# A change to a kernel

A Trainium2 kernel in raw Bass. Each change is traced through the code before it is run; then its result is given, and at the end why.

## The inputs

From the reference program:

~~~python
D_MODEL = 2048
BATCH = 1
SEQ = 256
DEPTH = 1
DEC_BATCH = 8
DEC_SEQ = 4
PAST_LEN = 1024
PAGE_SIZE = 128
MLSTM_HEADS = 8
MLSTM_DH = 128
MLSTM_W = MLSTM_HEADS * MLSTM_DH
MLSTM_CHUNK = 64
MOBA_HEADS = 8
MOBA_DH = 128
MOBA_W = MOBA_HEADS * MOBA_DH
MOBA_BLOCK = 256
MOBA_TOPK = 3
MOBA_QCHUNK = 32
N_MEM = 256
XATTN_HEADS = 4
XATTN_DH = 128
XATTN_W = XATTN_HEADS * XATTN_DH
D_FF = -(-8 * D_MODEL // (3 * 256)) * 256
NORM_EPS = 1e-6
IN_SPLITS = (MLSTM_W, MLSTM_W, MLSTM_W, MLSTM_W, 2 * MLSTM_HEADS, MOBA_W, MOBA_W, MOBA_W, D_MODEL, D_MODEL)
IN_WIDTH = sum(IN_SPLITS)
IN_OFFSETS = tuple(sum(IN_SPLITS[:i + 1]) for i in range(len(IN_SPLITS) - 1))
kernel_name = 'hybrid_mlstm_moba_xattn_decode_step'
~~~

The reference program's inputs, by name, type and shape:

~~~text
x_prompt: float32 [1, 256, 2048]
x_sample: float32 [8, 4, 2048]
cache_k: float32 [1, 80, 128, 8, 128]
cache_v: float32 [1, 80, 128, 8, 128]
cache_mem_k: float32 [1, 8, 256, 4, 128]
cache_mem_v: float32 [1, 8, 256, 4, 128]
state_C: float32 [1, 8, 8, 128, 128]
state_n: float32 [1, 8, 8, 128]
state_m: float32 [1, 8, 8]
page_table: int32 [8, 8]
mem_prompt: float32 [1, 256, 2048]
norm_mix: float32 [1, 2048]
w_in: float32 [1, 2048, 11280]
b_if: float32 [1, 16]
mh_gain: float32 [1, 1024]
w_proj_m: float32 [1, 1024, 2048]
w_proj_a: float32 [1, 1024, 2048]
w_out: float32 [1, 2048, 2048]
norm_xattn: float32 [1, 2048]
norm_mem: float32 [1, 2048]
w_xq: float32 [1, 2048, 512]
w_xk: float32 [1, 2048, 512]
w_xv: float32 [1, 2048, 512]
w_xo: float32 [1, 512, 2048]
norm_ffn: float32 [1, 2048]
w_ffn_gate: float32 [1, 2048, 5632]
w_ffn_up: float32 [1, 2048, 5632]
w_ffn_down: float32 [1, 5632, 2048]
norm_final: float32 [2048]
~~~

## The kernel

This version passes the check below. Parts that the changes do not touch are left out, as marked.

~~~python
import numpy as np
import concourse.bass as bass
from concourse import mybir
from contextlib import ExitStack
F32 = mybir.dt.float32
F32R = mybir.dt.float32r
I32 = mybir.dt.int32
ACT = mybir.ActivationFunctionType
ALU = mybir.AluOpType
AX = mybir.AxisListType.X
ds = bass.ds
P = 128
D = 2048
KT = D // P
TP, NB, TS = 256, 8, 4
NS = NB * TS
NT = TP + NS
H, DH = 8, 128
XH = 4
FF = 5632
PAGES, PAST = 8, 1024
BLOCKS = 4
# ... lines 23 to 25 left out
OWN = NS - TS
NEG = -1e30
EPS = 1e-6
SCALE = float(DH) ** -0.5
W_IF = 4 * H * DH
W_QA = W_IF + 2 * H
W_GM = W_QA + 3 * H * DH
W_GA = W_GM + D
SLOTS = 3
GROUPS = P // NS
UNIT = KT * 256
CONST = dict(ident=128, cadd=384, cdist=384, sadd=32, tri=128, tris=32, lastp=128, lasts=32,
             bmask=8, lastm=8, slopes=8, rank=4)
CW = sum(CONST.values())
def constants():
    at = np.arange(P)
# ... lines 42 to 68 left out
    own = np.arange(TS)[None]
    dec[:, PAST + OWN:PAST + NS] = np.where(own <= t[:, None], -slope[h][:, None] * (t[:, None] - own), NEG)
    return blob, np.tile(dec, (GROUPS, 1))
class Phase:
    def __init__(self, plan, iters, units, convs, tiles, slots=range(10 ** 3)):
# ... lines 74 to 85 left out
    def slot(self, u):
        return self.slots[u]
    def landed(self, i, u):
        s = self.slots[u]
        mine = 16 * sum(d for v, (d, r) in enumerate(self.units) if self.slots[v] == s and v <= u)
        return i * self.loads_per[s] + (self.loads0[s] + mine)
    def reads(self, i, u, n=0):
        s = self.slots[u]
        mine = sum(r for v, (d, r) in enumerate(self.units) if self.slots[v] == s and v < u)
        return i * self.reads_per[s] + (self.reads0[s] + mine + n)
    def conv(self, i, c):
        return i * self.convs + (self.conv0 + c)
    def half(self, c):
        return (self.conv0 + c) % 2
    def bank(self, t):
        return (self.tile0 + t) % 2
    def evacs(self, i, t):
        return i * (self.tiles // 2) + (self.tile0 + t) // 2
def wait(eng, sem, value):
    if not (isinstance(value, int) and value <= 0):
        eng.wait_ge(sem, value)
def hold(eng, sem, value):
    if not (isinstance(value, int) and value <= 0):
        eng.wait_ge(sem, value)
        eng.nop(nofuse=True)
class Chain:
    def __init__(self, eng, sem):
        self.eng, self.sem, self.base, self.k, self.i, self.per = eng, sem, 0, 0, 0, 0
    def loop(self, i, per):
        if isinstance(self.i, int) and self.i == 0 and self.per == 0:
            self.base += self.k
        self.i, self.per, self.k = i, per, 0
    def end(self, n):
# ... lines 119 to 121 left out
    def run(self, ins):
        ins.then_inc(self.sem, 1)
        self.k += 1
    def sync(self):
        self.eng.wait_ge(self.sem, self.i * self.per + (self.base + self.k))
def build(nc, a, o):
    N_PHYS = a["cache_k"].shape[1]
    plan = dict(loads=[0] * SLOTS, reads=[0] * SLOTS, convs=0, tiles=0)
    two = (1, 2)
    p_in = Phase(plan, 1, [(2, 1), (1, 1)], 0, 0)
# ... lines 132 to 141 stand in the diff
    p_xq = Phase(plan, 1, [two] * 2, 4, 4, (1, 2))
    p_xk = Phase(plan, 1, [(1, 1)] * 2, 0, 0, (0, 1))
    p_xv = Phase(plan, 1, [(1, 1)] * 2, 0, 0, (2, 0))
    p_xo = Phase(plan, 1, [two] * 2, 4, 0, (1, 2))
# ... lines 146 to 150 left out
    with ctx:
        arena_at = (nc.sbuf_base + 31) // 32 * 32
        top = [arena_at]
        def at(name, shape, offset, dt=F32):
            return nc.alloc_sbuf_tensor_at(name, shape, dt, offset=offset)
        def put(name, shape, dt=F32):
            off = top[0]
            n = 4 * int(np.prod(shape[1:]))
            top[0] = off + (n + 31) // 32 * 32
            assert top[0] <= nc.sbuf_usable_end, (name, top[0])
            return at(name, shape, off, dt)
        def sem(name):
            return ctx.enter_context(nc.semaphore(name))
# ... lines 164 to 173 stand in the diff
        gains = put("gains", [P, 88])
        bif = put("b_if", [16, 1])
        K = {}
        off = 0
        for name, w in CONST.items():
            K[name] = blob[:, off:off + w]
            off += w
        ident = K["ident"]
        free0 = top[0]
        hmh, hml = put("hm_hi", [P, H, NT], F32R), put("hm_lo", [P, H, NT], F32R)
        ha0 = top[0]
        hah, hal = put("ha_hi", [P, H, NT], F32R), put("ha_lo", [P, H, NT], F32R)
        s0 = top[0]
# ... lines 187 to 189 left out
        top[0] = free0
        first_scratch = norm_scratch(0, ("sq", "tmp", "ms", "r", "u"))
        top[0] = ha0
# ... lines 193 to 216 left out
        top[0] = s0
        qs, ks = put("a_qs", [P, H, NS]), put("a_ks", [P, H, NS])
        Vs = put("a_Vs", [NS, H, P])
# ... lines 220 to 224 left out
        dtab = put("d_table", [P, PAST + OWN + NS])
        ptab = put("d_pages", [1, NB * PAGES], I32)
# ... lines 227 to 244 stand in the diff
        later_scratch = norm_scratch(1, ("sq", "tmp"))
        top[0] = free0
        mxh, mxl = put("c_mem_hi", [P, KT, MEM], F32R), put("c_mem_lo", [P, KT, MEM], F32R)
        later_scratch += norm_scratch(1, ("ms", "r", "u"))
        assert top[0] <= s0
        top[0] = s0
# ... lines 251 to 253 left out
        top[0] = free0
# ... lines 255 to 262 left out
        top[0] = behind
# ... lines 264 to 266 left out
        top[0] = free0
# ... lines 268 to 270 left out
        top[0] = xn_at
# ... lines 272 to 275 left out
        B = [ctx.enter_context(nc.psum_tensor(f"bank{b}", [P, 512], F32)) for b in range(8)]
        G = B[0:2]
# ... lines 278 to 280 left out
        def sems(prefix, names):
            return [sem(prefix + n) for n in names.split()]
        const_in, ones_set, params_in, outs = sems("", "const_in ones_set params_in small_outputs_stored")
        landed = [sem(f"raw_landed{s}") for s in range(SLOTS)]
        slot_read = [sem(f"slot_read{s}") for s in range(SLOTS)]
        hi_ready, gemm_done = sems("", "hi_ready gemm_done")
        evac_done = [sem(f"evac_done{b}") for b in range(2)]
        tp_done, tp_even, tp_odd, gains_t, gains_set = sems("", "tp_done tp_even_copied tp_odd_copied gains_transposed gains_set")
# ... lines 289 to 300 left out
        (a_s1, a_x, a_p, a_pn, a_ptr, a_ptc, a_pv, a_tmp, a_hi, a_lo, a_ktr, a_kc, a_vtr, a_vc, a_ks, a_vs, a_vcp) = sems(
            "a_", "scores x_ready p_ready p_scaled p_transposed pt_copied pv tmp_ready h_hi h_lo k_transposed k_copied "
            "v_transposed v_copied k_stored v_stored v_sample_copied")
        (d_tab, d_pg, d_q, d_tr, d_ss, d_kta, d_ktd, d_sc, d_sm, d_p, d_pn, d_ptr, d_ptc, d_pv, d_va, d_ht, d_h,
# ... lines 305 to 311 stand in the diff
        c_s, c_x, c_p, c_pn, c_ptr, c_ptc = range(1, 7)
        c_sx, c_sp, c_spn, c_spt, c_spc = range(1, 6)
        f_a, f_hi, f_lo = sems("f_", "a_ready hi lo")
        y_gain, y_x, y_t, y_ev, y_sq, y_ms, y_ln, y_r, y_dve, y_act, y_out = sems("y_",
            "gain_in tile_ready tile_transposed tile_copied tile_squared ms_ready ln_ready r_ready rows_by_dve rows_by_act stored")
        block = ctx.enter_context(nc.Block())
        w_in = a["w_in"].rearrange("l (t p) n -> p (l t) n", p=P)
        def src256(s, j):
            return raw[s][:].rearrange("p (k c) -> p k c", c=256)[:, :, j * P:(j + 1) * P]
        def like(half, src):
            k, c = src.shape[1:]
            return half[:].rearrange("p k c -> p (k c)")[:, 0:k * c].rearrange("p (k c) -> p k c", c=c)
        def tok3(bank):
# ... lines 325 to 331 stand in the diff
            def load(ph, i, u, dst, src):
                s = ph.slot(u)
                hold(sp, slot_read[s], ph.reads(i, u))
                sp.dma_start(dst, src).then_inc(landed[s], 16)
            def full(ph, u):
                return raw[ph.slot(u)][:].rearrange("p (k c) -> p k c", c=256)
# ... lines 338 to 361 left out
            with sp.Fori(0, 4) as i:
                mo_(i)
            sp.wait_ge(a_s1, 1)
# ... lines 365 to 394 stand in the diff
            wo_loads(0)
            mp = a["mem_prompt"].rearrange("b (t p) d -> (b t) p d", p=P)
            load(p_min, 0, 0, raw[2][:, 0:D], mp[0])
            sp.dma_start(raw[2][:, D:2 * D], mp[1]).then_inc(landed[2], 16)
# ... lines 399 to 428 left out
        def _(gp):
# ... lines 430 to 440 left out
            def update(i):
# ... lines 442 to 446 left out
                hold(gp, m_cp, i + 1)
                gp.dma_start(cpo[:, ds(2 * i, 2), :], cP[:, :, 0:P]).then_inc(m_cps, 16)
                for hh in range(2):
# ... lines 450 to 455 stand in the diff
                load_c(i + 1)
            update(3)
            gp.wait_ge(m_no, 2)
            gp.dma_start(o["m_prompt"].rearrange("l b h -> (l b) h"), mt[P - 1:P, 1, :]).then_inc(outs, 16)
            gp.dma_start(o["m_sample"].rearrange("l b h -> (l b) h"), mt[TS - 1:NS:TS, 2, :]).then_inc(outs, 16)
            gp.dma_start(o["n_sample"].rearrange("l b h d -> (l b h) d"), noutS[:]).then_inc(outs, 16)
            gp.dma_start(o["n_prompt"].rearrange("l b h d -> (l b h) d"), noutP[:]).then_inc(outs, 16)
            def store_kv(i, ready, stored, st, op, os_):
                hold(gp, ready, i + 1)
                for t in range(2):
                    gp.dma_start(op[0, 0, t * P:(t + 1) * P, ds(2 * i, 2), :], st[:, t, :, :]).then_inc(stored, 16)
                gp.dma_start(os_.rearrange("l b t h d -> (l b t) h d")[:, ds(2 * i, 2), :], st[0:NS, 2, :, :]).then_inc(stored, 16)
            with gp.Fori(0, 4) as i:
# ... lines 469 to 474 stand in the diff
                    gp.dma_start(o[name][0, 0, t * P:(t + 1) * P].rearrange("t h d -> t (h d)"), st[:, t, :]).then_inc(c_out, 16)
            gp.wait_ge(gemm_done, p_dn[1].conv(0, 0))
            gp.dma_start(gbc[:], a["norm_final"].partition_broadcast(P)).then_inc(y_gain, 16)
            gp.wait_ge(c_out, 64)
            gp.wait_ge(m_c0s, 128)
# ... lines 480 to 484 left out
        def _(act):
            ac = Chain(act, ach)
            def hi(ph, i, u, c, src):
                act.wait_ge(landed[ph.slot(u)], ph.landed(i, u))
                wait(act, gemm_done, ph.conv(i, c - 1))
                nc.scalar.activation(like(wh[ph.half(c)], src), src, ACT.Copy).then_inc(hi_ready, 1)
# ... lines 491 to 595 left out
            def mo_evac(i, t):
# ... lines 597 to 599 left out
                scale = SCALE if u == 1 else 1.0
# ... lines 601 to 651 left out
            def k_copies(kts, tr_sem, ss_sem, mine, base, i, parity, copy, between=None):
                for n in range(parity, 16, 2):
                    act.wait_ge(tr_sem, i * 16 + (base + n + 1))
                    act.wait_ge(ss_sem, i * 16 + (base + n + 1))
                    copy(kts[n % 2][:], B[2 + n % 4][:].rearrange("p (h c) -> p h c", c=P)).then_inc(mine, 1)
                    if n == 4 and between:
# ... lines 658 to 701 stand in the diff
                act.wait_ge(tp_done, 9 + n + 1)
                t, k4 = n // 4, n % 4
                a_copy(memT[:, 4 * k4:4 * k4 + 4, t * P:(t + 1) * P], B[2 + n % 4][:].rearrange("p (k c) -> p k c", c=P)).then_inc(tp_even, 1)
            with act.Fori(1, 3) as i:
# ... lines 706 to 831 left out
        def _(dve):
            dc = Chain(dve, dch)
            def lo(ph, i, u, c, src):
                dve.wait_ge(hi_ready, ph.conv(i, c + 1))
                nc.vector.tensor_tensor(like(wl[ph.half(c)], src), src, like(wh[ph.half(c)], src).bitcast(F32),
                                        ALU.subtract).then_inc(slot_read[ph.slot(u)], 1)
# ... lines 838 to 935 left out
                        dc.run(nc.vector.tensor_tensor_reduce(out=X[:, hh, 0:P], in0=A[:, 0:P], in1=K["cadd"][:, 0:P], scale=1.0,
                                                              scalar=NEG, op0=ALU.add, op1=ALU.max, accum_out=gm[:, 0, hh:hh + 1]))
                        dc.run(nc.vector.tensor_tensor_reduce(out=X[:, hh, P:384], in0=A[:, 0:TP], in1=K["cadd"][:, P:384], scale=1.0,
                                                              scalar=NEG, op0=ALU.add, op1=ALU.max, accum_out=gm[:, 1, hh:hh + 1]))
# ... lines 940 to 1055 left out
                        dc.run(nc.vector.scalar_tensor_tensor(pX[:, hh, :], K["cdist"], K["slopes"][:, ds(2 * p + hh, 1)], B[2 + hh][:, 0:384],
                                                              ALU.mult, ALU.add))
# ... lines 1058 to 1087 left out
            dc.end(4)
            def k_copies(kts, tr_sem, ss_sem, mine, base, i):
                for n in range(1, 16, 2):
# ... lines 1091 to 1129 stand in the diff
            dve.wait_ge(a_vcp, 4)
            dve.wait_ge(a_lo, 4)
            dve.wait_ge(d_tab, 16)
# ... lines 1133 to 1183 stand in the diff
            def wo_body(i, first):
                for j in range(4):
                    if j or not first:
                        lo(p_wo, i, j // 2, j, src256(p_wo.slot(j // 2), j % 2))
# ... lines 1188 to 1390 left out
        def _(pe):
            mm = nc.tensor.matmul
            def tile(ph, i, u, c, t, n=NT, x_sem=None, x0=0, x=None):
                s, half, bank = ph.slot(u), ph.half(c), ph.bank(t)
                rh, rl = x or (xh, xl)
                out = G[bank][:, 0:n]
                pe.wait_ge(hi_ready, ph.conv(i, c + 1))
                wait(pe, evac_done[bank], ph.evacs(i, t))
                for k in range(KT):
                    if x_sem and k % 4 == 0:
                        pe.wait_ge(x_sem, x0 + k // 4 + 1)
                    mm(out, wh[half][:, k, :], rh[:, k, 0:n], start=k == 0, stop=False)
                    mm(out, wh[half][:, k, :], rl[:, k, 0:n], start=False, stop=False)
                pe.wait_ge(slot_read[s], ph.reads(i, u, c % 2 + 1))
                for k in range(KT):
                    last = mm(out, wl[half][:, k, :], rh[:, k, 0:n], start=False, stop=k == KT - 1)
                last.then_inc(gemm_done, 1)
# ... lines 1408 to 1412 left out
            def one(out, lhsT, rhs, start=True, stop=True):
                return mm(out, lhsT, rhs, start=start, stop=stop)
            def tr(out, src):
                n = src.shape[0]
                return nc.tensor.transpose(out, src, ident[0:n, 0:n])
# ... lines 1418 to 1586 left out
            def k_scores(ph, i, count, kts, base, src, score, between=None):
                for n in range(17):
# ... lines 1589 to 1596 left out
                    if n:
                        pe.wait_ge((d_kta, d_ktd)[(n - 1) % 2], count * 8 + (base // 2 + (n - 1) // 2 + 1))
                        for m in range(4):
                            last = score(n - 1, m, kts[(n - 1) % 2][:, m, :])
                            if m == 0 and n % 8 == 0:
                                last.then_inc(slot_read[ph.slot((n - 1) // 8)], 1)
                        last.then_inc(d_ss, 1)
            pe.wait_ge(d_tab, 16)
            pe.wait_ge(a_vcp, 4)
# ... lines 1606 to 1689 stand in the diff
            for n in range(8):
                t, k4 = n // 4, n % 4
                if n >= 4:
                    pe.wait_ge((tp_even, tp_odd)[n % 2], (5, 4)[n % 2] + (n - 4) // 2 + 1)
# ... lines 1694 to 1864 left out
~~~

## The check

Each version is built for the chip and then run in the instruction-level simulator with its race detector on. The run must end, and the outputs must be finite and agree with the reference within bounds. A version can fail by a data race, a semaphore race, a deadlock, NaN or inf, wrong values, a read of memory that it has not written, or a refusal by the build. The simulator fills memory that was never written with NaN and refuses most reads of bytes that still belong to an earlier tile. The race detector takes semaphore waits and drains, with what follows from them, as order. Queue order serves between TensorE's matmuls and transposes, except in the row-tile case below; on another engine it does not order a compute instruction's write after an earlier compute instruction's read, whatever the distance. It also counts as data races, when nothing orders them, two engines on one PSUM bank and 32-partition quadrant, reads included; two matmuls from different row tiles of one tiling mode into one bank and quadrant; and two Pool instructions in which different Q7 cores both read or both write the same 16 partitions, the cores being counted from each operand's start partition. A wait on an engine's compute instruction covers its earlier compute instructions. Most reads of SBUF or PSUM bytes last written under another tensor's name are refused, padding included.

## Change 1, to the kernel above

~~~diff
--- before.py
+++ after.py
@@ -132,10 +132,9 @@
     p_gate = Phase(plan, 1, [(1, 1)], 1, 1, (2,))
     p_ml = Phase(plan, 4, [two] * 4, 8, 8)
     p_mo = Phase(plan, 4, [two] * 3, 6, 6)
-    p_d0 = Phase(plan, 1, [(4, 1)] * 2, 0, 0)
-    p_d = Phase(plan, NB - 1, [(4, 1)] * 4, 0, 0, (0, 1, 0, 2))
-    p_d8 = Phase(plan, 1, [(4, 1)] * 2, 0, 0, (0, 2))
-    p_mx = Phase(plan, 8, [two, two, (2, 2)], 6, 4)
+    ring_free = list(plan["reads"])
+    p_gm = Phase(plan, NB, [two], 4, 4, (0,))
+    p_ga = Phase(plan, 8, [two] * 2, 4, 4, (0, 1))
     p_wo = Phase(plan, 4, [two] * 2, 4, 4)
     p_min = Phase(plan, 1, [(2, 1)], 0, 0, (2,))
     p_mem = Phase(plan, 1, [two] * 4, 8, 8, (0, 1, 2, 0))
@@ -164,10 +163,12 @@
         raw = [put(f"raw{s}", [P, UNIT]) for s in range(SLOTS)]
         wh = [put(f"w_hi{s}", [P, KT, P], F32R) for s in range(2)]
         wl = [put(f"w_lo{s}", [P, KT, P], F32R) for s in range(2)]
+        xT_at = top[0]
         xT = put("xT", [P, KT, NT])
         xn_at = top[0]
         xh, xl = put("xn_hi", [P, KT, NT], F32R), put("xn_lo", [P, KT, NT], F32R)
         xn_end = top[0]
+        blob_at = top[0]
         blob = put("consts", [P, CW])
         ones = put("ones", [P, P])
         grow = put("gain_rows", [88, P])
@@ -227,18 +228,25 @@
         moba_end = top[0]
         top[0] = s0 + 4 * (2 * H * NS + H * P)
         KTb = [put(f"d_KT{n}", [P, 4, P]) for n in range(2)]
-        hsd = put("d_h", [P, H, NS])
         qpad = put("d_qpad", [P, H * (NS + TS)])
         gs, geq, pen = put("d_gate", [P, BLOCKS]), put("d_eq", [P, BLOCKS]), put("d_pen", [P, BLOCKS])
         dmn, dmx, dsum = put("d_min", [P, 1]), put("d_max", [P, 1]), put("d_sum", [P, 1])
+        dp_at = top[0]
         DP = put("d_P", [P, PAST + NS])
-        PT = put("d_PT", [P, PAGES + 1, P])
+        PT = at("d_PT", [P, PAGES, P], dp_at)
+        PTown = put("d_PT_own", [NS, P])
         hrow = put("d_hrow", [P, 2 * P])
+        hsd = put("d_h", [P, H, NS])
+        assert top[0] <= s0 + 4 * KT * NT
+        top[0] = s0 + 4 * KT * NT
+        pm_w = put("w_pm_raw", [P, H * 256])
         assert top[0] <= moba_end - 4 * (PAST + OWN + NS) - 4 * NB * PAGES
+        U = at("x_um", [P, KT, NT], xT_at)
+        sg = at("x_gates", [P, 2, NT], blob_at + 4 * CONST["ident"])
+        assert 2 * NT <= CONST["cadd"] + CONST["cdist"]
         top[0] = s0
-        U = put("x_u", [P, KT, NT])
-        sg = put("x_gates", [P, 4, NT])
-        ut = put("x_tmp", [P, 2, NT])
+        U2 = put("x_u", [P, KT, NT])
+        ut = put("x_tmp", [P, NT])
         top[0] = s0
         memT = put("c_memT", [P, KT, MEM])
         behind = top[0]
@@ -305,7 +313,10 @@
          d_hi, d_lo) = sems("d_", "table_in pages_in q_ready k_transposed scores_done k_copied_even k_copied_odd scores_of_batch "
             "exponents_ready p_ready p_scaled p_transposed pt_copied pv "
             "h_rows h_transposed h_ready h_hi h_lo")
-        x_p, x_pe, x_uhi, x_ulo = sems("x_", "products products_read u_hi u_lo")
+        x_u, x_uhi, x_ulo, x_out, x_back = sems("x_", "u_ready u_hi u_lo stored loaded_again")
+        kv_landed = [sem(f"pages_landed{r}") for r in range(4)]
+        kv_read = [sem(f"pages_read{r}") for r in range(4)]
+        pm_landed, pm_read = sems("pm_", "landed read")
         (c_kvt, c_kvc, c_out, c_step, c_pv, c_sc, c_st, c_rows, c_sstep, c_spv, c_ctx, c_chi, c_clo, c_xo) = sems("c_",
             "kv_transposed kv_copied kv_stored prompt_step_done pv s_scores_done s_h_rows s_h_transposed sample_step_done "
             "s_pv ctx_ready ctx_hi ctx_lo xo_added")
@@ -325,7 +336,14 @@
             return bank[:, 0:384].rearrange("p (r c) -> p r c", c=P)
         def xo_src(j):
             return raw[p_xo.slot(j // 2)][:].rearrange("p (k c) -> p k c", c=1024)[:, :, (j % 2) * 512:(j % 2) * 512 + 512]
+        def ring(r):
+            return raw[1 + r // 2][:, (r % 2) * 2 * H * DH:(r % 2 + 1) * 2 * H * DH]
+        def pm_src(j):
+            return pm_w[:].rearrange("p (k c) -> p k c", c=256)[:, :, j * P:(j + 1) * P]
+        def pa_src(j):
+            return src256(p_ga.slot(1), j)[:, 0:H]
         gate_src = raw[2][:, 0:KT * P].rearrange("p (k c) -> p k c", c=P)
+        x_rows = nc.dram_tensor("x_transposed", [P, KT, NT], F32, kind="Internal").ap()
         @block.sync
         def _(sp):
             sp.dma_start(blob[:], a["blob"]).then_inc(const_in, 16)
@@ -365,30 +383,48 @@
             sp.dma_start(dtab[:], a["dec"]).then_inc(d_tab, 16)
             sp.dma_start(ptab[:], a["page_table"].rearrange("b n -> (b n)").unsqueeze(0)).then_inc(d_pg, 16)
             sp.wait_ge(d_pg, 16)
-            def pages(ph, i, u, b, first, cache):
-                s = ph.slot(u)
-                hold(sp, slot_read[s], ph.reads(i, u))
-                for n in range(4):
-                    page = sp.value_load(ptab[0:1, ds(b * PAGES + (first + n), 1)], min_val=0, max_val=N_PHYS - 1)
-                    sp.dma_start(raw[s][:, n * H * DH:(n + 1) * H * DH],
-                                 cache[0, ds(page, 1)].rearrange("a t h d -> (a t) (h d)")).then_inc(landed[s], 16)
-            for u in range(2):
-                pages(p_d0, 0, u, 0, 4 * u, a["cache_k"])
-            with sp.Fori(1, NB) as b:
-                for u in range(2):
-                    pages(p_d, b - 1, u, b, 4 * u, a["cache_k"])
-                for u in range(2):
-                    pages(p_d, b - 1, 2 + u, b - 1, 4 * u, a["cache_v"])
-            for u in range(2):
-                pages(p_d8, 0, u, NB - 1, 4 * u, a["cache_v"])
             def wt(name):
                 return a[name].rearrange("l (t p) n -> p (l t) n", p=P)
             w_pm, w_pa, w_out = wt("w_proj_m"), wt("w_proj_a"), wt("w_out")
-            with sp.Fori(0, 8) as i:
-                load(p_mx, i, 0, full(p_mx, 0), w_in[:, :, ds(i * 256 + W_GM, 256)])
-                load(p_mx, i, 1, full(p_mx, 1), w_in[:, :, ds(i * 256 + W_GA, 256)])
-                load(p_mx, i, 2, full(p_mx, 2)[:, 0:8], w_pm[:, :, ds(i * 256, 256)])
-                sp.dma_start(full(p_mx, 2)[:, 8:16], w_pa[:, :, ds(i * 256, 256)]).then_inc(landed[p_mx.slot(2)], 16)
+            def gm_load(b):
+                load(p_gm, b, 0, full(p_gm, 0), w_in[:, :, ds(b * 256 + W_GM, 256)])
+            def pm_load(b):
+                hold(sp, pm_read, b * 2)
+                sp.dma_start(pm_w[:].rearrange("p (k c) -> p k c", c=256), w_pm[:, :, ds(b * 256, 256)]).then_inc(pm_landed, 16)
+            def pages(b, r, cache, read_before):
+                hold(sp, kv_read[r], read_before)
+                for n in range(2):
+                    page = sp.value_load(ptab[0:1, ds(b * PAGES + (2 * r + n), 1)], min_val=0, max_val=N_PHYS - 1)
+                    sp.dma_start(ring(r)[:, n * H * DH:(n + 1) * H * DH],
+                                 cache[0, ds(page, 1)].rearrange("a t h d -> (a t) (h d)")).then_inc(kv_landed[r], 16)
+            gm_load(0)
+            for r in range(4):
+                sp.wait_ge(slot_read[1 + r // 2], ring_free[1 + r // 2])
+                pages(0, r, a["cache_k"], 0)
+            sp.wait_ge(a_lo, 4)
+            sp.wait_ge(a_ks, 16 * 12)
+            sp.wait_ge(a_vs, 16 * 12)
+            pm_load(0)
+            with sp.Fori(0, NB - 1) as b:
+                gm_load(b + 1)
+                for r in range(4):
+                    pages(b, r, a["cache_v"], b * 2 + 1)
+                pm_load(b + 1)
+                for r in range(4):
+                    pages(b + 1, r, a["cache_k"], b * 2 + 2)
+            def ga_load(i):
+                load(p_ga, i, 0, full(p_ga, 0), w_in[:, :, ds(i * 256 + W_GA, 256)])
+            def pa_load(i):
+                load(p_ga, i, 1, full(p_ga, 1)[:, 0:H], w_pa[:, :, ds(i * 256, 256)])
+            ga_load(0)
+            for r in range(4):
+                pages(NB - 1, r, a["cache_v"], 2 * NB - 1)
+            for r in range(4):
+                sp.wait_ge(kv_read[r], 2 * NB)
+            pa_load(0)
+            with sp.Fori(1, 8) as i:
+                ga_load(i)
+                pa_load(i)
             def wo_loads(i):
                 for u in range(2):
                     load(p_wo, i, u, full(p_wo, u), w_out[:, :, ds(i * 512 + u * 256, 256)])
@@ -450,6 +486,9 @@
                     hold(gp, m_cadd, 2 * i + hh + 1)
                     gp.dma_start(co[:, ds(2 * i + hh, 1), :, :].rearrange("k h b v -> k (h b) v"), C0[:, hh, :, :]).then_inc(m_c0s, 16)
             load_c(0)
+            gp.wait_ge(tp_even, 5)
+            gp.wait_ge(tp_odd, 4)
+            gp.dma_start(x_rows, xT[:]).then_inc(x_out, 16)
             with gp.Fori(0, 3) as i:
                 update(i)
                 hold(gp, m_c0s, 32 * i + 32)
@@ -469,6 +508,9 @@
                 store_kv(i, a_vc, a_vs, vst, o["v_prompt"], o["v_sample"])
                 nc.gpsimd.tensor_copy(Vs[:, ds(2 * i, 2), :], vst[0:NS, 2, :, :]).then_inc(a_vcp, 1)
                 store_kv(i, a_kc, a_ks, kst, o["k_prompt"], o["k_sample"])
+            with gp.Fori(0, 8) as i:
+                hold(gp, x_u, i * 2 + 2)
+                gp.dma_start(xT[:, ds(i * 2, 2), :], x_rows[:, ds(i * 2, 2), :]).then_inc(x_back, 16)
             gp.wait_ge(c_kvc, 4)
             for st, name in ((mVt, "mem_v_prompt"), (mKt, "mem_k_prompt")):
                 for t in range(2):
@@ -658,44 +700,58 @@
                         between()
             def a_copy(dst, src):
                 return nc.scalar.activation(dst, src, ACT.Copy)
-            def d_batch(b, k, v):
-                def pt_copy():
-                    act.wait_ge(d_ptr, b)
-                    a_copy(PT[0:NS, PAGES, :], B[7][0:NS, 0:P])
-                    for q in range(2):
-                        last = a_copy(PT[:, 4 * q:4 * q + 4, :], B[q][:].rearrange("p (n c) -> p n c", c=P))
-                    last.then_inc(d_ptc, 1)
-                if k:
-                    k_copies(KTb, d_tr, d_ss, d_kta, 0, b, 0, a_copy, pt_copy if v else None)
-                    act.wait_ge(d_sm, b + 1)
-                    nc.scalar.activation(DP[:], DP[:], ACT.Exp, bias=dmx[:], accum_out=dsum[:]).then_inc(d_p, 1)
-                else:
-                    pt_copy()
-                if v:
-                    act.wait_ge(d_pv, b)
-                    a_copy(hrow[:], B[2][:, 0:2 * P]).then_inc(d_va, 1)
-            d_batch(0, True, False)
+            def gate_evac(ph, i, t):
+                act.wait_ge(gemm_done, ph.conv(i, t + 1))
+                nc.scalar.activation(sg[:, t, :], G[ph.bank(t)][:, 0:NT], ACT.Exp, scale=-1.0).then_inc(evac_done[ph.bank(t)], 1)
+            def pm_hi(b, j):
+                act.wait_ge(pm_landed, b * 16 + 16)
+                wait(act, gemm_done, p_gm.conv(b, 1 + j))
+                nc.scalar.activation(like(wh[p_gm.half(2 + j)], pm_src(j)), pm_src(j), ACT.Copy).then_inc(hi_ready, 1)
+            def rows_out(b):
+                act.wait_ge(d_pv, b)
+                a_copy(hrow[:], B[4][:, 0:2 * P]).then_inc(d_va, 1)
+            def d_batch(b, first):
+                for j in range(2):
+                    hi(p_gm, b, 0, j, src256(p_gm.slot(0), j))
+                if not first:
+                    rows_out(b)
+                for n in range(0, 16, 2):
+                    act.wait_ge(d_tr, b * 16 + (n + 1))
+                    act.wait_ge(d_ss, b * 16 + (n + 1))
+                    a_copy(KTb[0][:], B[2][:].rearrange("p (h c) -> p h c", c=P)).then_inc(d_kta, 1)
+                gate_evac(p_gm, b, 0)
+                pm_hi(b, 0)
+                act.wait_ge(d_sm, b + 1)
+                nc.scalar.activation(DP[:], DP[:], ACT.Exp, bias=dmx[:], accum_out=dsum[:]).then_inc(d_p, 1)
+                gate_evac(p_gm, b, 1)
+                pm_hi(b, 1)
+                act.wait_ge(d_ptr, b + 1)
+                a_copy(PTown[:], B[4][0:NS, 2 * P:3 * P])
+                for q in range(2):
+                    last = a_copy(PT[:, 4 * q:4 * q + 4, :], B[2 + q][:].rearrange("p (n c) -> p n c", c=P))
+                last.then_inc(d_ptc, 1)
+            d_batch(0, True)
             with act.Fori(1, NB) as b:
-                d_batch(b, True, True)
-            d_batch(NB, False, True)
+                d_batch(b, False)
+            hi(p_ga, 0, 0, 0, src256(p_ga.slot(0), 0))
+            rows_out(NB)
+            hi(p_ga, 0, 0, 1, src256(p_ga.slot(0), 1))
             act.wait_ge(d_h, NB + 1)
             a_copy(hah[:, :, TP:NT], hsd[:]).then_inc(d_hi, 1)
-            def mx_evac(i, t):
-                act.wait_ge(gemm_done, p_mx.conv(i, t + 1))
-                nc.scalar.activation(sg[:, t, :], G[p_mx.bank(t)][:, 0:NT], ACT.Exp, scale=-1.0).then_inc(evac_done[p_mx.bank(t)], 1)
-            def mx_body(i):
-                for j in range(6):
-                    hi(p_mx, i, j // 2, j, src256(p_mx.slot(j // 2), j % 2))
-                    if j == 2:
-                        act.wait_ge(x_pe, 4 * i + 4)
-                    if j >= 2:
-                        mx_evac(i, j - 2)
-            with act.Fori(0, 8) as i:
-                mx_body(i)
+            def ga_body(i, first):
+                for j in range(2):
+                    if not first:
+                        hi(p_ga, i, 0, j, src256(p_ga.slot(0), j))
+                for j in range(2):
+                    gate_evac(p_ga, i, j)
+                    hi(p_ga, i, 1, 2 + j, pa_src(j))
+            ga_body(0, True)
+            with act.Fori(1, 8) as i:
+                ga_body(i, False)
             hi(p_wo, 0, 0, 0, src256(p_wo.slot(0), 0))
-            act.wait_ge(x_pe, 4 * 8 + 4)
             for q in range(4):
-                a_copy(xh[:, 4 * q:4 * q + 4, :], U[:, 4 * q:4 * q + 4, :]).then_inc(x_uhi, 1)
+                act.wait_ge(x_u, 4 * q + 4)
+                a_copy(xh[:, 4 * q:4 * q + 4, :], U2[:, 4 * q:4 * q + 4, :]).then_inc(x_uhi, 1)
             for j in range(1, 4):
                 hi(p_wo, 0, j // 2, j, src256(p_wo.slot(j // 2), j % 2))
             for n in (0, 2, 4, 6):
@@ -1091,39 +1147,63 @@
                     dve.wait_ge(tr_sem, i * 16 + (base + n + 1))
                     dve.wait_ge(ss_sem, i * 16 + (base + n + 1))
                     nc.vector.tensor_copy(kts[1][:], B[2 + n % 4][:].rearrange("p (h c) -> p h c", c=P)).then_inc(mine, 1)
-            def d_batch(b, k, v):
-                if k:
-                    nc.vector.tensor_copy(qpad[:].rearrange("p (h c) -> p h c", c=NS + TS)[:, :, 0:TS],
-                                          qs[:, :, ds(b * TS, TS)]).then_inc(d_q, 1)
-                    k_copies(KTb, d_tr, d_ss, d_ktd, 0, b)
-                    dve.wait_ge(d_sc, b + 1)
-                    for q in range(2):
-                        dc.run(nc.vector.reduce_sum(gs[:, 2 * q:2 * q + 2], B[6 + q][:].rearrange("p (n c) -> p n c", c=256), AX))
-                    dc.sync()
-                    dc.run(nc.vector.tensor_reduce(dmn[:], gs[:], AX, ALU.min))
-                    dc.sync()
-                    dc.run(nc.vector.scalar_tensor_tensor(geq[:], gs[:], dmn[:], K["rank"], ALU.is_equal, ALU.mult))
-                    dc.sync()
-                    dc.run(nc.vector.reduce_max(dmx[:], geq[:], AX))
-                    dc.sync()
-                    dc.run(nc.vector.tensor_scalar(pen[:], geq[:], dmx[:], NEG, ALU.is_equal, ALU.mult))
-                    dc.sync()
-                    for n in range(BLOCKS):
-                        dc.run(nc.vector.scalar_tensor_tensor(DP[:, n * 256:(n + 1) * 256], B[6 + n // 2][:, (n % 2) * 256:(n % 2) * 256 + 256],
-                                                              pen[:, n:n + 1], dtab[:, n * 256:(n + 1) * 256], ALU.add, ALU.add))
-                    dc.run(nc.vector.tensor_tensor(DP[:, PAST:], B[1][:, 256:256 + NS], dtab[:, ds(b * -TS + (PAST + OWN), NS)], ALU.add))
-                    dc.sync()
-                    dc.run(nc.vector.reduce_max(dmx[:], DP[:], AX))
-                    dc.sync()
-                    nc.vector.tensor_scalar(dmx[:], dmx[:], -1.0, None, ALU.mult).then_inc(d_sm, 1)
-                    dve.wait_ge(d_p, b + 1)
-                    dc.run(nc.vector.reciprocal(dsum[:], dsum[:]))
-                    dc.sync()
-                    nc.vector.tensor_scalar(DP[:], DP[:], dsum[:], None, ALU.mult).then_inc(d_pn, 1)
-                if v:
-                    dve.wait_ge(d_ht, b)
-                    nc.vector.tensor_copy(hsd[:, :, ds(b * TS - TS, TS)],
-                                          B[1][:, 0:H * (NS + TS)].rearrange("p (h c) -> p h c", c=NS + TS)[:, :, 0:TS]).then_inc(d_h, 1)
+            def gate_sig(ph, i, t, n):
+                for b in range(t, t + n):
+                    dve.wait_ge(evac_done[ph.bank(b)], ph.evacs(i, b) + 1)
+                dc.run(nc.vector.tensor_scalar(sg[:, t:t + n, :], sg[:, t:t + n, :], 1.0, None, ALU.add))
+                dc.sync()
+                dc.run(nc.vector.reciprocal(sg[:, t:t + n, :], sg[:, t:t + n, :]))
+                dc.sync()
+            def pm_lo(b, j):
+                dve.wait_ge(hi_ready, p_gm.conv(b, 3 + j))
+                nc.vector.tensor_tensor(like(wl[p_gm.half(2 + j)], pm_src(j)), pm_src(j),
+                                        like(wh[p_gm.half(2 + j)], pm_src(j)).bitcast(F32), ALU.subtract).then_inc(pm_read, 1)
+            def rows_in(b):
+                dve.wait_ge(d_ht, b)
+                nc.vector.tensor_copy(hsd[:, :, ds(b * TS - TS, TS)],
+                                      B[5][:, 0:H * (NS + TS)].rearrange("p (h c) -> p h c", c=NS + TS)[:, :, 0:TS]).then_inc(d_h, 1)
+            def d_batch(b, first):
+                nc.vector.tensor_copy(qpad[:].rearrange("p (h c) -> p h c", c=NS + TS)[:, :, 0:TS],
+                                      qs[:, :, ds(b * TS, TS)]).then_inc(d_q, 1)
+                for j in range(2):
+                    lo(p_gm, b, 0, j, src256(p_gm.slot(0), j))
+                for n in range(1, 16, 2):
+                    dve.wait_ge(d_tr, b * 16 + (n + 1))
+                    dve.wait_ge(d_ss, b * 16 + (n + 1))
+                    nc.vector.tensor_copy(KTb[1][:], B[3][:].rearrange("p (h c) -> p h c", c=P)).then_inc(d_ktd, 1)
+                    if n == 5 and not first:
+                        rows_in(b)
+                dve.wait_ge(d_sc, b + 1)
+                for q in range(2):
+                    dc.run(nc.vector.reduce_sum(gs[:, 2 * q:2 * q + 2], B[6 + q][:].rearrange("p (n c) -> p n c", c=256), AX))
+                dc.sync()
+                dc.run(nc.vector.tensor_reduce(dmn[:], gs[:], AX, ALU.min))
+                dc.sync()
+                dc.run(nc.vector.scalar_tensor_tensor(geq[:], gs[:], dmn[:], K["rank"], ALU.is_equal, ALU.mult))
+                dc.sync()
+                dc.run(nc.vector.reduce_max(dmx[:], geq[:], AX))
+                dc.sync()
+                dc.run(nc.vector.tensor_scalar(pen[:], geq[:], dmx[:], NEG, ALU.is_equal, ALU.mult))
+                dc.sync()
+                for n in range(BLOCKS):
+                    dc.run(nc.vector.scalar_tensor_tensor(DP[:, n * 256:(n + 1) * 256], B[6 + n // 2][:, (n % 2) * 256:(n % 2) * 256 + 256],
+                                                          pen[:, n:n + 1], dtab[:, n * 256:(n + 1) * 256], ALU.add, ALU.add))
+                dc.run(nc.vector.tensor_tensor(DP[:, PAST:], B[5][:, 256:256 + NS], dtab[:, ds(b * -TS + (PAST + OWN), NS)], ALU.add))
+                dc.sync()
+                dc.run(nc.vector.reduce_max(dmx[:], DP[:], AX))
+                dc.sync()
+                nc.vector.tensor_scalar(dmx[:], dmx[:], -1.0, None, ALU.mult).then_inc(d_sm, 1)
+                pm_lo(b, 0)
+                dve.wait_ge(d_p, b + 1)
+                dc.run(nc.vector.reciprocal(dsum[:], dsum[:]))
+                dc.sync()
+                nc.vector.tensor_scalar(DP[:], DP[:], dsum[:], None, ALU.mult).then_inc(d_pn, 1)
+                pm_lo(b, 1)
+                gate_sig(p_gm, b, 0, 2)
+                for j in range(2):
+                    dve.wait_ge(gemm_done, p_gm.conv(b, 3 + j))
+                    nc.vector.tensor_tensor(U[:, ds(b * 2 + j, 1), :], G[p_gm.bank(2 + j)][:, 0:NT].unsqueeze(1), sg[:, j:j + 1, :],
+                                            ALU.mult).then_inc(evac_done[p_gm.bank(2 + j)], 1)
             dve.wait_ge(a_kc, 4)
             dve.wait_ge(a_ks, 16 * 12)
             dve.wait_ge(a_vs, 16 * 12)
@@ -1133,51 +1213,47 @@
             dc.run(nc.vector.memset(qpad[:], 0.0))
             dc.sync()
             nc.vector.engine_nop().then_inc(d_h, 1)
-            d_batch(0, True, False)
-            D_DVE = 13
+            dve.wait_ge(x_out, 16)
+            d_batch(0, True)
+            D_DVE = 15
             with dve.Fori(1, NB) as b:
                 dc.loop(b - 1, D_DVE)
-                d_batch(b, True, True)
+                d_batch(b, False)
             dc.end(NB - 1)
-            d_batch(NB, False, True)
+            lo(p_ga, 0, 0, 0, src256(p_ga.slot(0), 0))
+            rows_in(NB)
+            lo(p_ga, 0, 0, 1, src256(p_ga.slot(0), 1))
             dve.wait_ge(d_hi, 1)
             nc.vector.tensor_tensor(hal[:, :, TP:NT], hsd[:], hah[:, :, TP:NT].bitcast(F32), ALU.subtract).then_inc(d_lo, 1)
             dve.wait_ge(d_lo, 1)
-            def mx_tail(i, j):
-                dve.wait_ge(x_p, i * 2 + (j + 1))
-                dc.run(nc.vector.tensor_tensor(ut[:, 0, :], B[2 + 2 * j][:, 0:NT], sg[:, j, :], ALU.mult))
-                dc.run(nc.vector.tensor_tensor(ut[:, 1, :], B[3 + 2 * j][:, 0:NT], sg[:, 2 + j, :], ALU.mult))
+            def ga_tail(i, j):
+                dve.wait_ge(gemm_done, p_ga.conv(i, 3 + j))
+                dc.run(nc.vector.tensor_tensor(ut[:], G[p_ga.bank(2 + j)][:, 0:NT], sg[:, j, :], ALU.mult))
                 dc.sync()
-                nc.vector.tensor_tensor(U[:, ds(i * 2 + j, 1), :], ut[:, 0:1, :], ut[:, 1:2, :], ALU.add).then_inc(x_pe, 2)
-                dve.wait_ge(x_pe, 4 * i + (2 * j + 6))
-            nc.vector.engine_nop().then_inc(x_pe, 4)
-            def mx_sig(i, t):
-                for b in (t, t + 1):
-                    dve.wait_ge(evac_done[p_mx.bank(b)], p_mx.evacs(i, b) + 1)
-                dc.run(nc.vector.tensor_scalar(sg[:, t:t + 2, :], sg[:, t:t + 2, :], 1.0, None, ALU.add))
-                dc.sync()
-                dc.run(nc.vector.reciprocal(sg[:, t:t + 2, :], sg[:, t:t + 2, :]))
-                dc.sync()
-            def mx_body(i, first):
-                for j in range(6):
-                    if 0 < j < 3 and not first:
-                        mx_tail(i - 1, j - 1)
-                    lo(p_mx, i, j // 2, j, src256(p_mx.slot(j // 2), j % 2))
-                    if j == 3:
-                        mx_sig(i, 0)
-                mx_sig(i, 2)
-            mx_body(0, True)
+                nc.vector.tensor_tensor(U2[:, ds(i * 2 + j, 1), :], U[:, ds(i * 2 + j, 1), :], ut[:].unsqueeze(1), ALU.add).then_inc(x_u, 1)
+                nc.vector.engine_nop().then_inc(evac_done[p_ga.bank(2 + j)], 1)
+            def ga_body(i, first):
+                for j in range(2):
+                    if not first:
+                        lo(p_ga, i, 0, j, src256(p_ga.slot(0), j))
+                        ga_tail(i - 1, j)
+                for j in range(2):
+                    lo(p_ga, i, 1, 2 + j, pa_src(j))
+                    gate_sig(p_ga, i, j, 1)
+            ga_body(0, True)
             with dve.Fori(1, 8) as i:
-                dc.loop(i - 1, 8)
-                mx_body(i, False)
+                dc.loop(i - 1, 6)
+                ga_body(i, False)
             dc.end(7)
-            mx_tail(7, 0)
             lo(p_wo, 0, 0, 0, src256(p_wo.slot(0), 0))
-            mx_tail(7, 1)
             for q in range(4):
+                if q == 3:
+                    ga_tail(7, 0)
+                    ga_tail(7, 1)
                 dve.wait_ge(x_uhi, q + 1)
-                nc.vector.tensor_tensor(xl[:, 4 * q:4 * q + 4, :], U[:, 4 * q:4 * q + 4, :], xh[:, 4 * q:4 * q + 4, :].bitcast(F32),
+                nc.vector.tensor_tensor(xl[:, 4 * q:4 * q + 4, :], U2[:, 4 * q:4 * q + 4, :], xh[:, 4 * q:4 * q + 4, :].bitcast(F32),
                                         ALU.subtract).then_inc(x_ulo, 1)
+            dve.wait_ge(x_back, 16 * 8)
             def add_to_x(ph, i, t, conv, m):
                 dve.wait_ge(gemm_done, ph.conv(i, conv + 1))
                 nc.vector.tensor_tensor(xT[:, m, :], xT[:, m, :], G[ph.bank(t)][:, 0:NT].unsqueeze(1), ALU.add).then_inc(evac_done[ph.bank(t)], 1)
@@ -1606,84 +1682,102 @@
             pe.wait_ge(evac_done[p_mo.bank(5)], p_mo.evacs(3, 5) + 1)
             pe.wait_ge(a_kc, 4)
             pe.drain().then_inc(d_ss, 2)
-            def d_batch(b, k, v):
-                def pt():
-                    pe.wait_ge(d_h, b)
-                    hold(pe, d_pn, b)
-                    for n in range(PAGES):
-                        tr(B[n // 4][:, (n % 4) * P:(n % 4 + 1) * P], DP[:, n * P:(n + 1) * P])
-                    tr(B[7][0:NS, 0:P], DP[:, PAST:PAST + NS]).then_inc(d_ptr, 1)
-                def pt_out():
-                    pe.wait_ge(d_ptc, b)
-                if k:
-                    ph, i = (p_d, b - 1) if v else (p_d0, 0)
-                    def src(n, m):
-                        c = (n // 2 % 4) * H * DH + (4 * (n % 2) + m) * DH
-                        return raw[ph.slot(n // 8)][:, c:c + DH]
-                    def score(n, m, kt):
-                        page, h = n // 2, 4 * (n % 2) + m
-                        return one(B[6 + page // 4][m * NS:(m + 1) * NS, (page % 4) * P:(page % 4 + 1) * P],
-                                   qpad[:, h * NS:(h + 1) * NS], kt, start=h < GROUPS, stop=h >= GROUPS)
-                    pe.wait_ge(d_q, b + 1)
-                    if v:
-                        pe.wait_ge(d_sm, b)
-                    k_scores(ph, i, b, KTb, 0, src, score, (pt, pt_out) if v else None)
-                    pe.wait_ge(d_h, b if v else 1)
-                    for h in range(H):
-                        m = h % GROUPS
-                        last = one(B[1][m * NS:(m + 1) * NS, 256:256 + NS], qpad[:, h * NS:(h + 1) * NS], ks[:, h, :],
-                                   start=h < GROUPS, stop=h >= GROUPS)
-                    last.then_inc(d_sc, 1)
-                else:
-                    pt()
-                if v:
-                    ph, i, u0 = (p_d, b - 1, 2) if k else (p_d8, 0, 0)
-                    pe.wait_ge(d_ptc, b)
-                    out = [B[2][m * NS:(m + 1) * NS, 0:2 * P].rearrange("r (j d) -> r j d", d=P) for m in range(GROUPS)]
-                    own = Vs[:].rearrange("s (j m) d -> s m j d", m=GROUPS)
-                    for u in range(2):
-                        s = ph.slot(u0 + u)
-                        pe.wait_ge(landed[s], ph.landed(i, u0 + u))
-                        for n in range(4):
-                            val = raw[s][:, n * H * DH:(n + 1) * H * DH].rearrange("p (j m d) -> p m j d", m=GROUPS, d=P)
-                            for m in range(GROUPS):
-                                last = one(out[m], PT[:, 4 * u + n, m * NS:(m + 1) * NS], val[:, m], start=u == 0 and n == 0, stop=False)
-                        last.then_inc(slot_read[s], 1)
-                    for m in range(GROUPS):
-                        last = one(out[m], PT[0:NS, PAGES, m * NS:(m + 1) * NS], own[:, m], start=False)
-                    last.then_inc(d_pv, 1)
-                    if k:
-                        pe.wait_ge(d_sm, b + 1)
+            def gm_part(b, first, end):
+                half, out = p_gm.half(0), G[p_gm.bank(0)][:, 0:NT]
+                for n in range(first, end):
+                    if n == 0:
+                        pe.wait_ge(hi_ready, p_gm.conv(b, 1))
+                        wait(pe, evac_done[p_gm.bank(0)], p_gm.evacs(b, 0))
+                    if n == 2 * KT:
+                        pe.wait_ge(slot_read[0], p_gm.reads(b, 0, 1))
+                    if n < 2 * KT:
+                        last = mm(out, wh[half][:, n // 2, :], (xh, xl)[n % 2][:, n // 2, :], start=n == 0, stop=False)
                     else:
-                        pe.wait_ge(d_h, b)
-                    hold(pe, d_va, b)
-                    for j in range(2):
-                        last = tr(B[1][:, j * P:(j + 1) * P], hrow[:, j * P:(j + 1) * P])
-                    last.then_inc(d_ht, 1)
-            d_batch(0, True, False)
+                        last = mm(out, wl[half][:, n - 2 * KT, :], xh[:, n - 2 * KT, :], start=False, stop=n == 3 * KT - 1)
+                if end == 3 * KT:
+                    last.then_inc(gemm_done, 1)
+            def half_tile(ph, i, j, rh, rl, read, at_least):
+                half, out, bank = ph.half(2 + j), G[ph.bank(2 + j)][:, 0:NT], ph.bank(2 + j)
+                pe.wait_ge(hi_ready, ph.conv(i, 3 + j))
+                wait(pe, evac_done[bank], ph.evacs(i, 2 + j))
+                for k in range(H):
+                    mm(out, wh[half][:, k, :], rh[:, k, :], start=k == 0, stop=False)
+                    mm(out, wh[half][:, k, :], rl[:, k, :], start=False, stop=False)
+                pe.wait_ge(read, at_least)
+                for k in range(H):
+                    last = mm(out, wl[half][:, k, :], rh[:, k, :], start=False, stop=k == H - 1)
+                last.then_inc(gemm_done, 1)
+            def rows_t(b):
+                pe.wait_ge(d_va, b)
+                for j in range(2):
+                    last = tr(B[5][:, j * P:(j + 1) * P], hrow[:, j * P:(j + 1) * P])
+                last.then_inc(d_ht, 1)
+            def d_batch(b, first):
+                gm_part(b, 0, 16)
+                if not first:
+                    rows_t(b)
+                pe.wait_ge(d_q, b + 1)
+                for n in range(17):
+                    if n < 16:
+                        r, page = n // 4, n // 2 % 2
+                        if n % 4 == 0:
+                            pe.wait_ge(kv_landed[r], b * 64 + 32)
+                        for m in range(4):
+                            c = page * H * DH + (4 * (n % 2) + m) * DH
+                            last = tr(B[2 + n % 2][:, m * P:(m + 1) * P], ring(r)[:, c:c + DH])
+                        last.then_inc(d_tr, 1)
+                        gm_part(b, 16 + 2 * n, 18 + 2 * n)
+                    if n:
+                        pe.wait_ge((d_kta, d_ktd)[(n - 1) % 2], b * 8 + ((n - 1) // 2 + 1))
+                        page = (n - 1) // 2
+                        for m in range(4):
+                            h = 4 * ((n - 1) % 2) + m
+                            last = one(B[6 + page // 4][m * NS:(m + 1) * NS, (page % 4) * P:(page % 4 + 1) * P],
+                                       qpad[:, h * NS:(h + 1) * NS], KTb[(n - 1) % 2][:, m, :], start=h < GROUPS, stop=h >= GROUPS)
+                            if m == 0 and n % 4 == 0:
+                                last.then_inc(kv_read[n // 4 - 1], 1)
+                        last.then_inc(d_ss, 1)
+                pe.wait_ge(d_h, b + 1)
+                for h in range(H):
+                    m = h % GROUPS
+                    last = one(B[5][m * NS:(m + 1) * NS, 256:256 + NS], qpad[:, h * NS:(h + 1) * NS], ks[:, h, :],
+                               start=h < GROUPS, stop=h >= GROUPS)
+                last.then_inc(d_sc, 1)
+                tile(p_gm, b, 0, 1, 1)
+                half_tile(p_gm, b, 0, hmh, hml, pm_read, b * 2 + 1)
+                hold(pe, d_pn, b + 1)
+                for n in range(PAGES):
+                    tr(B[2 + n // 4][:, (n % 4) * P:(n % 4 + 1) * P], DP[:, n * P:(n + 1) * P])
+                tr(B[4][0:NS, 2 * P:3 * P], DP[:, PAST:PAST + NS]).then_inc(d_ptr, 1)
+                half_tile(p_gm, b, 1, hmh, hml, pm_read, b * 2 + 2)
+                pe.wait_ge(d_ptc, b + 1)
+                out = [B[4][m * NS:(m + 1) * NS, 0:2 * P].rearrange("r (j d) -> r j d", d=P) for m in range(GROUPS)]
+                own = Vs[:].rearrange("s (j m) d -> s m j d", m=GROUPS)
+                for r in range(4):
+                    pe.wait_ge(kv_landed[r], b * 64 + 64)
+                    for n in range(2):
+                        val = ring(r)[:, n * H * DH:(n + 1) * H * DH].rearrange("p (j m d) -> p m j d", m=GROUPS, d=P)
+                        for m in range(GROUPS):
+                            last = one(out[m], PT[:, 2 * r + n, m * NS:(m + 1) * NS], val[:, m], start=r == 0 and n == 0, stop=False)
+                    last.then_inc(kv_read[r], 1)
+                for m in range(GROUPS):
+                    last = one(out[m], PTown[:, m * NS:(m + 1) * NS], own[:, m], start=False)
+                last.then_inc(d_pv, 1)
+            d_batch(0, True)
             with pe.Fori(1, NB) as b:
-                d_batch(b, True, True)
-            d_batch(NB, False, True)
-            pe.wait_ge(d_lo, 1)
-            with pe.Fori(0, 8) as i:
-                for j in range(4):
-                    tile(p_mx, i, j // 2, j, j)
+                d_batch(b, False)
+            def ga_body(i, first):
                 for j in range(2):
-                    c = 4 + j
-                    half = p_mx.half(c)
-                    pe.wait_ge(hi_ready, p_mx.conv(i, c + 1))
-                    pe.wait_ge(x_pe, 4 * i + (2 * j + 2))
-                    for n, (rh, rl) in enumerate(((hmh, hml), (hah, hal))):
-                        out = B[2 + 2 * j + n][:, 0:NT]
-                        for k in range(H):
-                            mm(out, wh[half][:, H * n + k, :], rh[:, k, :], start=k == 0, stop=False)
-                            mm(out, wh[half][:, H * n + k, :], rl[:, k, :], start=False, stop=False)
-                    pe.wait_ge(slot_read[p_mx.slot(2)], p_mx.reads(i, 2, j + 1))
-                    for n, rh in enumerate((hmh, hah)):
-                        for k in range(H):
-                            last = mm(B[2 + 2 * j + n][:, 0:NT], wl[half][:, H * n + k, :], rh[:, k, :], start=False, stop=k == H - 1)
-                    last.then_inc(gemm_done, 1)
-                    pe.drain().then_inc(x_p, 1)
+                    tile(p_ga, i, 0, j, j)
+                    if first and not j:
+                        rows_t(NB)
+                if first:
+                    pe.wait_ge(d_lo, 1)
+                for j in range(2):
+                    half_tile(p_ga, i, j, hah, hal, slot_read[p_ga.slot(1)], p_ga.reads(i, 1, j + 1))
+            ga_body(0, True)
+            with pe.Fori(1, 8) as i:
+                ga_body(i, False)
             for j in range(4):
                 tile(p_wo, 0, j // 2, j, j, x_sem=None if j else x_ulo)
             pe.wait_ge(landed[2], p_min.landed(0, 0))
~~~

### Trace

1. Hunks in order.
- Phases: `p_d0/p_d/p_d8/p_mx` become `p_gm` (8 trips, slot 0, 4 convs, 4 tiles) and `p_ga` (8 trips, slots 0 and 1); `ring_free` copies `plan["reads"]`.
- SBUF: `PT` over `DP`; `PTown`, `pm_w`; `U` over `xT`; `sg` over cadd/cdist; `U2`, `ut` at `s0`.
- Semaphores: `x_u`, `x_out`, `x_back`, `kv_landed/kv_read` by four, `pm_landed/pm_read`.
- Views `ring`, `pm_src`, `pa_src`; DRAM `x_rows`.
- SP: pages through a four-part ring, interleaved with gate and projection loads.
- Pool: stores xT, reloads it in eight pieces.
- ACT, DVE, PE: decode batches interleaved with `p_gm`, then `p_ga`. K transposes use B2/B3, PV B4, rows and own scores B5, scores B6/B7, gemm B0/B1.

2. Space from `s0`: qs, ks, Vs take 6144 B; KTb to 10240; qpad (1152) to 11392; six small tiles of 32 B to 11584; DP (4224) to 15808; PTown to 16320; hrow to 17344; hsd to 18368. The assert limit is 4*16*288 = 18432, met. `pm_w` runs 18432 to 26624; its limit depends on tiles in left-out lines. `sg` is 576 floats against 768.

3. Ring. `raw[1 + r // 2]` halves hold 2048 floats, two pages of 1024. K waits are `b * 64 + 32`, V waits `b * 64 + 64`; each loads 2 x 16 per r. For b=0: 32, 64; b=3: 224, 256; b=7: 480, 512. `kv_read[n // 4 - 1]` fires at n=4, 8, 12, 16 on a score matmul issued after the four transposes of that r; matmuls complete in program order, as the Trainium skill's TensorE page says. So K leaves 2b+1, V leaves 2b+2, matching SP's holds `b * 2 + 1` and `b * 2 + 2`, and the final `2 * NB` before `pa_load(0)` and the later `raw[2]` load. Page indices agree: n//2 in scores, `2 * r + n` in PT.

4. Can SP block a cycle? In trip b, `gm_load(b + 1)` needs both `lo` of batch b, which DVE issues before its K copies. V pages need K reads; `pm_load(b + 1)` needs `pm_lo(b, 1)`, which needs no V; K pages of b+1 need PV of b. PE reaches each in that order. No cycle.

5. Gemm counts. `gm_part` covers 0..16, then 16+2n to 18+2n, ending at 48 = 3*KT for n=15. At 32 (n=8) it waits for the first `lo`, already on DVE ahead of the copies. Tiles 0, 1, 2, 3 finish as gm_part, `tile`, `half_tile`, `half_tile`; hi of c waits through c-2, and `pm_hi` uses `conv(b, 1 + j)`, the same rule. Tile 2 reuses tile 0's bank after ACT's `gate_evac`; tile 3 after tile 1. Next trip's tile 0 waits for DVE's `U` multiply, which also frees `sg[:, 0]`. The alternating ACT and DVE increments of `evac_done` are ordered, since each tile waits for the previous evacuation.

6. K copies. `d_ss` starts at 2 from the drain, so copy n needing `b * 16 + n + 1` means score n-2 is done. Transpose n into B2 or B3 follows the copy of n-2, waited for one trip before. Batch b+1's first transpose follows `d_ptc`, so ACT has left B2/B3.

7. PT over DP: is DP still needed? ACT writes after `d_ptr`, attached to the last transpose of DP. DVE's next DP writes follow `d_sc` of b+1, behind PV on PE. Every DP byte is rewritten, `DP[:, PAST:]` included, before Exp reads it. Names hold: PT is written by `a_copy` before PE reads it.

8. B4 and B5. PV writes B4 after `d_ptc`; `rows_out` reads it, and PE's next B4 write comes after `d_va`. `rows_in` reads columns 36h..36h+3, at most 255, all written by `rows_t`. Own scores in columns 256..287 wait `d_h >= b + 1`: the nop gives 1, `rows_in(b)` gives b+1. The final `d_h` is 9 = NB+1, as ACT waits.

9. Walk of batch 0's middle. PE: own scores, tile 1, half_tile 0. ACT: gate_evac 0, pm_hi 0, wait `d_sm`, Exp, gate_evac 1, pm_hi 1, then `d_ptr`. DVE: `d_sm`, pm_lo 0, wait `d_p`, `d_pn`, pm_lo 1, gate_sig. PE's `pm_read` 1 and `d_pn` come from DVE lines that need no later PE work. It progresses.

10. Chain constants. Batch: 2+1+1+1+1+4+1+1+1 = 13, and gate_sig adds 2, so `D_DVE = 15`. ga trip: two tails of 1, two gate_sig of 2, so 6. Both match.

11. xT round trip. The Pool store waits `tp_even` 5 and `tp_odd` 4; PE's printed `(5, 4)` baseline shows the nine first tiles. DVE waits `x_out` before any write of `U`. Reload i waits `x_u >= 2i+2`, carried by the add that reads U chunks 2i and 2i+1. DVE waits `x_back` 128 before `add_to_x`. The DRAM read follows the DRAM write through `x_out` and `x_u`. xT is rewritten under its own name.

12. `U2` over qs, hsd, hrow, DP: its first write waits `gemm_done` of p_ga tile 2, after PE's PV and `rows_t(NB)`; ACT's read of hsd is covered by `d_hi`. `ut` over `pm_w` comes after `pm_lo(7, 1)`, which itself follows ACT's `pm_hi` through `hi_ready`.

13. ga order. Trip i: lo 0, tail 0, lo 1, tail 1; hi 0 needs tile 2 of i-1, hi 1 tile 3, neither needing the tail. At the end, `x_u` is 14 after the tails of 6; ACT's q=0..2 need at most 12, then DVE runs both tails of 7 and q=3 needs 16. ACT overwrites `xh` after gate_evac(7, 1), so PE's last xn tile is done; `xl` follows by `x_uhi`. `hmh` is ordered before half_tile by `d_q`; `hah` by `d_lo`.

14. `sg` over cadd/cdist: DVE's mask reads precede `d_q`, which PE awaits before `d_tr`, which ACT awaits before the first gate_evac.

15. `pm_load(0)` writes old MoBA bytes. SP waits `a_lo` 4, `a_ks` 192, `a_vs` 192, but not `a_vcp`, the Pool copy out of `vst`. That copy stands before the last `a_ks` DMA in Pool's queue. Whether `vst` lies at 18432..26624 is in left-out lines, and the Trainium skill does not say that a Pool-issued DMA's completion covers an earlier Pool copy's read. Open, but nothing printed shows an overlap.

16. Weighing: counts, banks and aliases close. The riskiest shown access is `U` over `xT`, closed by `dve.wait_ge(x_out, 16)` and `hold(gp, x_u, i * 2 + 2)`. The remaining risk is a data race at `pm_w` or an SBUF assert in unseen sizes. A pass is forecast.

Verdict before the run: it passes the check (chance of passing: 75 in 100).

### Result

The version failed with a data race.

~~~text
RaceCondition: Single-core race (core 0)
WRITE(w_pm_raw_151) without proper synchronization with prior op READ(a_vst_131) which is Pool instruction #72, but this WRITE is only synchronized with Pool instructions through #65. The current op is SDMA packets on HWDGE queue of SP (qSPDynamicHW) engines 0,1,2,3,4,5,6,7,8,9,10,11,12,13,14,15 (#57 on engine 0).
Prior Instruction I-1268 :  PL TensorCopy out=[dt.float32@a_Vs_124_set:R[Pool_tmp_1269][[1024, 32], [1, 256]]] in=[dt.float32@a_vst_131_set+512:[[768, 32], [1, 256]]]  update:S[a_v_sample_copied]++1
Current Instruction I-437 :  SP DMACopy wait:S[a_v_stored]>=192 out=[dt.float32@w_pm_raw_151_set:[[2048, 128], [256, 8], [1, 256]]] in=[dt.float32@w_proj_m_dram_set:[[2048, 128], [262144, 8], [1, 256]]] queue=qSPDynamicHW mode=Copy oob_is_err=True cce_op=AluOpType.bypass single_packet=False ant_dge_precooked=True  update:S[pm_landed]+=16
~~~

## Why change 1 failed

Another version passed the same check. Against the failing version:

~~~diff
--- before.py
+++ after.py
@@ -404,6 +404,7 @@
             sp.wait_ge(a_lo, 4)
             sp.wait_ge(a_ks, 16 * 12)
             sp.wait_ge(a_vs, 16 * 12)
+            sp.wait_ge(a_vcp, 4)
             pm_load(0)
             with sp.Fori(0, NB - 1) as b:
                 gm_load(b + 1)
@@ -1228,6 +1229,7 @@
             dve.wait_ge(d_lo, 1)
             def ga_tail(i, j):
                 dve.wait_ge(gemm_done, p_ga.conv(i, 3 + j))
+                wait(dve, x_u, i * 2 + j)
                 dc.run(nc.vector.tensor_tensor(ut[:], G[p_ga.bank(2 + j)][:, 0:NT], sg[:, j, :], ALU.mult))
                 dc.sync()
                 nc.vector.tensor_tensor(U2[:, ds(i * 2 + j, 1), :], U[:, ds(i * 2 + j, 1), :], ut[:].unsqueeze(1), ALU.add).then_inc(x_u, 1)
~~~

`pm_load(0)` makes SP write `pm_w` over bytes that held `vst`. Before it stand `sp.wait_ge(a_lo, 4)`, `sp.wait_ge(a_ks, 16 * 12)` and `sp.wait_ge(a_vs, 16 * 12)`. The two store counts, 4 trips x 3 DMAs x 16 = 192, show that the stores have read `kst` and `vst`. Another reader remains: `nc.gpsimd.tensor_copy(Vs[:, ds(2 * i, 2), :], vst[0:NS, 2, :, :]).then_inc(a_vcp, 1)`, issued after each trip's V stores. The K stores come after it in Pool's queue, but hold only for `a_kc`, never for `a_vcp`. The message therefore finds SP ordered through Pool instruction #65 only, while the copy, I-1268, is #72.

The deciding rule comes from the check: between a Pool copy and SP's DMA, only semaphore waits and drains, with what follows from them, count as order. The GPSIMD page likewise says that completion gates what waits on an instruction's own semaphore.

The first hunk's `sp.wait_ge(a_vcp, 4)` covers all four copies. It is a real ordering and cures the race. On a chip the outcome is unclear: SP's write could corrupt V rows still being read, but it waits for later K stores.

The trace in hindsight. Step 15 reached the exact pair and named the missing `a_vcp`, then closed with "nothing printed shows an overlap". The printed waits pointed to one: `sp.wait_ge(a_vs, 16 * 12)` directly before `pm_load(0)` protects store reads of `vst`, so it is needed there only if `pm_w` lies over that tile. The later K stores gave no order under the stated check. In the earlier kernel the decode tiles put from `KTb` on were written by compute engines behind `dve.wait_ge(a_vcp, 4)` and `pe.wait_ge(a_vcp, 4)`; SP's new write bypasses both.

Step 12 checked `ut` only against `pm_w`. `ut` is now one buffer: a trip's second tail overwrites it with no wait on the preceding `U2` add that reads it. The removed `mx_tail` ended in `dve.wait_ge(x_pe, 4 * i + (2 * j + 6))`, which covered this. `gate_sig` syncs separate trips, but only `lo` or nothing lies between the two tails. By the check's same-engine rule that is likely a second race; not run in this version.

To carry over. When a DMA from another queue takes over a region, list every earlier reader of the old tile, engine copies as well as stores, and require a wait that covers each one. For an engine copy, a later DMA in the same engine's queue does not count as order under this check.
